# A change to a kernel

A Trainium2 kernel in raw Bass. Each change is traced through the code before it is run; then its result is given, and at the end why.

## The inputs

From the reference program:

~~~python
D_MODEL = 1024
BATCH = 1
SEQ = 512
DEPTH = 1
CHUNK = 64
N_MEM = 256
HEAD_DIM = 64
D_MIX = D_MODEL
FOX_HEADS = D_MIX // 2 // HEAD_DIM
CHK_HEADS = D_MIX // 2 // HEAD_DIM
D_FOX = FOX_HEADS * HEAD_DIM
D_CHK = CHK_HEADS * HEAD_DIM
LEFT_CHUNKS = 8
BAND = (LEFT_CHUNKS + 1) * CHUNK
MAX_REL = 128
N_REL = 2 * MAX_REL + 1
Q_BLOCK = 128
MEM_HEADS = 4
MEM_HEAD_DIM = D_MODEL // MEM_HEADS
D_FF = 4 * D_MODEL
EPS = 1e-6
D_IN = 3 * D_FOX + FOX_HEADS + 3 * D_CHK
D_MIX_2 = D_MODEL
ATT_HEADS = 8
ATT_KV_HEADS = 2
ATT_HEAD_DIM = 64
WINDOW = 128
ATT_BLOCK = 128
GLA_HEADS = 4
GLA_DK = 64
GLA_DV = 128
GLA_GATE_RANK = 16
GLA_TAU = 16.0
GLA_CHUNK = 64
PEER_HEADS = 8
PEER_QDIM = 256
N_KEYS = 128
N_EXPERTS = N_KEYS * N_KEYS
PEER_TOPK = 16
PEER_BLOCK = 128
NORM_EPS = 1e-6
ATT_Q_W = ATT_HEADS * ATT_HEAD_DIM
ATT_KV_W = ATT_KV_HEADS * ATT_HEAD_DIM
GLA_QK_W = GLA_HEADS * GLA_DK
GLA_V_W = GLA_HEADS * GLA_DV
IN_WIDTH = sum(IN_SIZES)
_drawn_inputs = setup_inputs
def setup_inputs(seed=0):
    out = dict(first_inputs(seed))
    for name, value in second_inputs(seed + 1).items():
        if name != "x":
            out[name + "_2"] = value
    return out
def setup_inputs(seed=0):
    import zlib
    import numpy as np
    out = dict(_drawn_inputs(seed))
    spreads = {}
    factors = {'b_ada_2': 6.126,
     'norm1_w_2': 8.0,
     'attn_sinks_2': 8.0,
     'gla_gate_bias_2': 8.0,
     'gla_norm_w_2': 8.0,
     'norm2_w_2': 8.0,
     'peer_wq_2': 7.655,
     'peer_subkeys_2': 7.643,
     'peer_u_2': 8.0,
     'peer_v_2': 7.606,
     'final_norm_w_2': 2.736}
    for name, (base, spread) in spreads.items():
        noise = np.random.default_rng([zlib.crc32(name.encode()), seed]).standard_normal(out[name].shape)
        drawn = base * np.exp(spread * noise) if base else spread * noise
        out[name] = __import__('jax').numpy.asarray(drawn.astype(out[name].dtype))
    for name, factor in factors.items():
        out[name] = (out[name] * factor).astype(out[name].dtype)
    return out
~~~

## The kernel

This version passes the check below. Parts that the changes do not touch are left out, as marked.

~~~python
from contextlib import ExitStack
import numpy as np
import concourse.bass as bass
from concourse import mybir
F32 = mybir.dt.float32
BF16 = mybir.dt.bfloat16
U32 = mybir.dt.uint32
ALU = mybir.AluOpType
ACT = mybir.ActivationFunctionType
AX = mybir.AxisListType
P = 128
TOK = 512
NB = TOK // P
D = 1024
KT = D // P
COLS = 512
EPS = 1e-6
NEG = -1e30
HEADS = 8
HD = 64
SPAN = 64
MAX_REL = 128
REL_W = TOK + P - 1
MEM = 256
MB = MEM // P
MEM_HEADS = 4
MEM_HD = D // MEM_HEADS
FF_T = 4 * D // P
SWA_HEADS = 8
GLA_HEADS = 4
GLA_DV = 128
GLA_RANK = 16
GLA_TAU = 16.0
GLA_HALVES = [1, 2, 4, 8, 16, 32, 64, 128, 256]
PEER_HEADS = 8
TOPK = 16
SLOTS = PEER_HEADS * TOPK
N_KEYS = 128
CAND_PARTS = [(0, 1, 16), (1, 1, 8), (2, 2, 5), (4, 4, 3), (8, 8, 1)]
CAND = sum(na * nb for _, na, nb in CAND_PARTS)
assert all(any(a0 <= a < a0 + na and TOPK // (a + 1) <= nb for a0, na, nb in CAND_PARTS) for a in range(TOPK))
RING = 8
TURNS = SLOTS // RING
QUARTERS = 4
CHUNKS = 2 * QUARTERS
SHARED = range(1, RING, 2)
W_SLOTS = 3
# ... lines 48 to 51 left out
LATE = [("out", 0, i) for i in range(2)] + [("out", 1, i) for i in range(2)]
# ... lines 53 to 56 left out
def late(*event):
    return G_OUT2 + LATE.index(event)
(N_MIX, N_Y, N_MEM, N_MEMPRE, N_MEMY, N_FF, N_ATT2, N_Y2, N_PEER) = range(9)
STATS = {N_MIX: 0, N_Y: 4, N_MEM: 12, N_MEMPRE: 14, N_FF: 18, N_ATT2: 22, N_PEER: 26}
BLOCKS = {N_MIX: 0, N_Y: 4, N_MEM: 8, N_MEMPRE: 10, N_FF: 14, N_ATT2: 18, N_PEER: 22}
(GC_MIX, GC_Y, GC_MEMKV, GC_MEMPRE, GC_FF, GC_ATT2, GC_PEER) = range(7)
U_FOX, U_CHK, U_MEM, U_SWA, U_END = 0, 32, 64, 80, 112
def unit(u):
    if u < U_CHK:
        return "fox", u // NB, u % NB, (u % NB + 1) * P
    if u < U_MEM:
        return "chk", (u - U_CHK) // NB, u % NB, (u % NB + 1) * P
    if u < U_SWA:
        return "mem", (u - U_MEM) // NB, u % NB, MEM
    return "swa", (u - U_SWA) // NB, u % NB, (P if u % NB == 0 else 2 * P)
def build(nc, A, out):
    ctx = ExitStack()
    with ctx:
        def sb(name, shape, dt=F32):
            return ctx.enter_context(nc.sbuf_tensor(name, shape, dt))
        def sem(name):
            return ctx.enter_context(nc.semaphore(name))
        bank = [ctx.enter_context(nc.psum_tensor(f"bank{i}", [P, COLS], F32)) for i in range(8)]
        X = sb("x_res", [P, NB, D])
        XN = sb("x_norm", [P, NB, D])
        HT = sb("h_T", [P, KT, TOK])
        W = sb("weights", [P, W_SLOTS, KT * COLS])
        AREA = sb("area", [P, 16384])
        SCR = sb("scratch", [P, 4096])
        GROW = sb("gain_rows", [P, 2, D])
        GATE = sb("gate_rows", [P, 2, D])
        NWROW = sb("gla_norm_row", [P, COLS])
# ... lines 89 to 115 left out
        def area(lo, n, **dims):
            v = AREA[:, lo:lo + n]
            return v.rearrange("p (a b) -> p a b", **dims) if dims else v
# ... lines 119 to 127 left out
        FH = area(0, 16384, b=TOK)
# ... lines 129 to 138 left out
        left = NWROW[:].rearrange("p (a b) -> p a b", b=N_KEYS)
# ... lines 140 to 148 left out
        def scr(lo, n, dt=None, **dims):
            v = SCR[:, lo:lo + n]
            v = v.bitcast(dt) if dt else v
            return v.rearrange("p (a b) -> p a b", **dims) if dims else v
        topv, topi = scr(0, 256, b=TOPK), scr(256, 256, U32, b=TOPK)
        topf, bestv = scr(512, 64, b=TOPK), scr(576, 128, b=TOPK)
        bestp, bestf, eid = scr(704, 32, U32, b=TOPK), scr(736, 32, b=TOPK), scr(768, 32, b=TOPK)
        gates, expert = scr(800, 128, b=TOPK), scr(928, 256, U32, b=SLOTS)
        hid, wgt = scr(1184, 128), scr(1312, 128)
        hslot, gsum, ginv = scr(1440, 8), scr(1448, 8), scr(1456, 8)
        idx = scr(1464, 16, U32, b=RING)
        iota = scr(1480, CAND)
        cand, candl, cande = (scr(1536 + 2 * CAND * i, 2 * CAND, b=CAND) for i in range(3))
        ring = W[:, 1:3, :].rearrange("p a (b c) -> p (a b) c", c=D)
        onehot = [t[:, 0:TOPK * CAND].rearrange("p (k c) -> p k c", c=CAND)
                  for t in (levelmask[:].rearrange("p a b -> p (a b)"), SCR[:, 2048:3072])]
        acc = SCR[:, 3072:4096]
# ... lines 166 to 171 left out
        row_landed = [sem(f"row_landed{i}") for i in range(RING)]
# ... lines 173 to 186 left out
        wq_landed, sub_done, top_done = map(sem, ("wq_landed", "sub_done", "top_done"))
        gate_in, gate_exp, expert_ready, staged, claimed = map(sem, ("gate_in", "gate_exp", "expert_ready", "staged", "claimed"))
        slot_free = [sem(f"slot_free{i}") for i in range(RING)]
# ... lines 190 to 203 left out
        def used(c):
            if ends[c]:
                return proj_done, sum(ends[:c + 1])
            return w_used, ends[:c + 1].count(0)
        @block.sync
        def _(sp):
            for b in range(NB):
                sp.dma_start(X[:, b, :], A["x"][b]).then_inc(x_landed, 16)
            sp.dma_start(gcol[:], A["gain_cols"]).then_inc(consts_landed, 16)
            sp.dma_start(bfcol[:], A["b_fgt"]).then_inc(consts_landed, 16)
            sp.dma_start(wf[:], A["w_fgt"]).then_inc(consts_landed, 16)
            sp.dma_start(bada[:], A["b_ada"]).then_inc(consts_landed, 16)
            sp.dma_start(gbcol[:], A["gla_gate_bias"]).then_inc(consts_landed, 16)
            sp.dma_start(up[:], A["gla_gate_up"]).then_inc(consts_landed, 16)
            sp.dma_start(sinks[:], A["sinks"].partition_broadcast(P)).then_inc(consts_landed, 16)
            for c in range(C_END):
                if c >= W_SLOTS:
                    sp.wait_ge(*used(c - W_SLOTS))
                sp.dma_start(W[:, c % W_SLOTS, :], chunks[c]).then_inc(w_landed[c % W_SLOTS], 16)
                if c == C_IN + 2:
                    for i in range(2):
                        sp.dma_start(GROW[:, i, :], A["gain_rows"][i].partition_broadcast(P)).then_inc(rows_landed, 16)
                    for i in range(4):
                        sp.dma_start(NWROW[:, i * P:(i + 1) * P], A["gla_norm"].partition_broadcast(P)).then_inc(rows_landed, 16)
                if c == C_IN + 5:
                    sp.wait_ge(y_done, U_MEM)
                    sp.dma_start(MX, A["mem"]).then_inc(mem_landed, 16)
                if c == C_MO:
                    sp.wait_ge(x_ready, NB)
                    sp.dma_start(GROW[:, 0, :], A["gain_rows"][2].partition_broadcast(P)).then_inc(row2_landed, 16)
                if c == C_FF1 + 4:
                    sp.wait_ge(x_ready, 2 * NB)
                    sp.dma_start(GROW[:, 1, :], A["gain_rows"][3].partition_broadcast(P)).then_inc(row3_landed, 16)
            sp.wait_ge(proj_done, G_OUT2)
            sp.dma_start(subT, A["subkeys"]).then_inc(sub_landed, 16)
            sp.wait_ge(go_ready, NB)
            for i in range(4):
                sp.dma_start(wq[:, i, :], A["w_pq"][i]).then_inc(wq_landed, 16)
            for b in range(NB):
                sp.wait_ge(fin_ready, b + 1)
                sp.dma_start(out[b], XN[:, b, :]).then_inc(out_landed, 16)
            sp.wait_ge(out_landed, 16 * NB)
        @block.gpsimd
        def _(pool):
            steps = [0]
            def link(ins):
                steps[0] += 1
                ins.then_inc(pool_step, 1)
                pool.wait_ge(pool_step, steps[0])
# ... lines 253 to 270 left out
            for n, m in enumerate(GLA_HALVES[:7]):
                g = levelmask[:, n + 1, :].rearrange("p (g r) -> p g r", r=2 * m)
                G = P // (2 * m)
# ... lines 274 to 282 left out
            for h in range(HEADS):
                if h >= 2:
                    pool.wait_ge(mx_ready, U_CHK + NB * (h - 1))
                pool.dma_start(relb[:, h % 2, :], bass.AP(A["rel"].tensor, h * REL_W, [[1, P], [1, TOK]])).then_inc(rel_landed[h % 2], 16)
            pool.wait_ge(y_done, U_END)
            def keys(l):
                pool.wait_ge(fade_out, l + 1)
                if l >= 2:
                    pool.wait_ge(ga_done, NB * l)
                pool.tensor_tensor(gk2[:, l % 2], gkT, fade[:, l % 2], ALU.mult).then_inc(gk_ready, 1)
            keys(0)
            keys(1)
            pool.wait_ge(ga_out, NB)
            for l in range(7):
                for b in range(NB):
                    n = NB * l + b
                    pool.wait_ge(ga_masked, n + 1)
                    if l > 0:
                        pool.wait_ge(ga_added, n - NB + 1)
                    pool.tensor_tensor(attd[:, b, :], attd[:, b, :], masked[:, n % 4, :], ALU.add).then_inc(ga_added, 1)
                keys(l + 2)
            pool.wait_ge(y_done, U_END)
            pool.wait_ge(go_ready, NB)
            pool.iota(iota, [[1, CAND]], 0, 0, allow_small_or_imprecise_dtypes=True).then_inc(claimed, 1)
            pool.wait_ge(proj_done, late("out", NB - 1, 1) + 1)
            for b in range(NB):
                for table in range(2):
                    base = TURNS * (2 * b + table)
                    src = A["peer_v"] if table else A["peer_u"]
                    with pool.Fori(0, QUARTERS) as it:
                        pool.wait_ge(expert_ready, it + (QUARTERS * b + 1))
                        for turn in range(4):
                            pool.tensor_copy(idx[:, turn % 2, :], expert[:, b % 2, bass.ds(it * (4 * RING) + turn * RING, RING)]).then_inc(staged, 1)
                            pool.wait_ge(staged, it * 4 + (base + turn + 1))
                            for k in range(RING):
                                pool.wait_ge(slot_free[k], it * 4 + (base + turn + 1))
                                pool.sem_inc(claimed, 1)
                                pool.indirect_dma_start(ring[:, k, :], None, src, bass.IndirectOffsetOnAxis(ap=idx[:, turn % 2, k:k + 1], axis=0)).then_inc(row_landed[k], 16)
        @block.scalar
        def _(act):
            steps = [0]
            def link(ins):
                steps[0] += 1
                ins.then_inc(act_step, 1)
                act.wait_ge(act_step, steps[0])
            def root(i, width):
                act.activation(ssq[:, i:i + 1], ssq[:, i:i + 1], ACT.Sqrt, scale=1.0 / width, bias=epsc[:]).then_inc(ss_ready, 1)
            def squares(n, blocks=None):
                for b in range(NB) if blocks is None else blocks:
                    if n == N_MIX:
                        act.wait_ge(x_landed, 16 * NB)
                    else:
                        done = {N_MEMPRE: 0, N_FF: 1, N_ATT2: 2, N_PEER: 3}[n]
                        act.wait_ge(x_ready, NB * done + b + 1)
                    i = STATS[n] + b
                    link(act.activation(XN[:, b, :], X[:, b, :], ACT.Square, accum_out=ssq[:, i:i + 1]))
                    root(i, D)
            def transposed(n, dst, width, scale, bias=None):
                for k in range(KT):
                    j = KT * n + k
                    act.wait_ge(tp_done, j + 1)
                    src = bank[4 + j % 4][:, 0:width]
                    if scale is None:
                        ins = act.copy(dst[:, k, 0:width], src)
                    elif bias is None:
                        ins = act.activation(dst[:, k, 0:width], src, ACT.Copy, scale=scale[:, k:k + 1])
                    else:
                        ins = act.activation(dst[:, k, 0:width], src, ACT.Identity, scale=scale[:, k:k + 1], bias=bias[:, k:k + 1])
                    ins.then_inc(ht_ready, 1)
            def evac(g, dst, rows=P, width=COLS, scale=1.0, at=None):
                act.wait_ge(proj_done, g + 1)
                src = bank[g % 4 if at is None else at][0:rows, 0:width]
                act.activation(dst, src, ACT.Copy, scale=scale).then_inc(proj_out, 1)
            def evac_post(s, first, banks=None):
                for half in range(2):
                    for b in range(NB):
# ... lines 359 to 362 left out
                        t = psq[:, s, b, half:half + 1]
                        act.activation(src[:], src[:], ACT.Square, accum_out=t).then_inc(proj_out, 1)
                        if half == 1:
                            act.wait_ge(proj_out, g + 1)
# ... lines 367 to 491 left out
            def evac_late(kind, b):
                for i in range(16 if kind == "query" else 2):
# ... lines 494 to 497 left out
                    elif kind == "query":
                        if b > 0 and i % 4 == 0:
                            act.wait_ge(sub_done, QUARTERS * (b - 1) + i // 4 + 1)
                        evac(g, pqT[:, i, :], width=P)
                    else:
# ... lines 503 to 508 left out
            def evac_queries(b):
                evac_late("turn", b)
                evac_late("query", b)
                evac_late("token", b)
            def exponentials(b):
                act.wait_ge(gate_in, b + 1)
                act.activation(gates, gates, ACT.Exp).then_inc(gate_exp, 1)
            def gelus(b):
                act.wait_ge(hid_ready, b + 1)
                act.activation(hid, hid, ACT.Gelu).then_inc(hid_gelu, 1)
            def final_squares(b):
                act.wait_ge(fin_x, b + 1)
                i = 30 + b
                link(act.activation(XN[:, b, :], X[:, b, :], ACT.Square, accum_out=ssq[:, i:i + 1]))
                act.activation(ssq[:, i:i + 1], ssq[:, i:i + 1], ACT.Sqrt, scale=1.0 / D, bias=epsc[:]).then_inc(fin_rms, 1)
# ... lines 524 to 532 left out
            for b in range(NB):
# ... lines 534 to 538 left out
                with act.Fori(0, TURNS) as it:
                    for i, k in enumerate(SHARED):
                        act.wait_ge(slot_free[k], it + (base + 1))
                        act.activation(wdiag[:, i, :], ident[:], ACT.Copy,
                                       scale=wgt[:, bass.ds(it * RING + k, 1)]).then_inc(wdiag_ready, 1)
                if b + 1 < NB:
                    exponentials(b + 1)
# ... lines 546 to 549 left out
        def _(pe):
            def transposes(n, src, blocks):
                for k in range(KT):
                    j = KT * n + k
                    if j >= 4:
                        pe.wait_ge(ht_ready, j - 3)
                    for b in range(blocks):
                        ins = pe.transpose(bank[4 + j % 4][:, b * P:(b + 1) * P], src[:, b, k * P:(k + 1) * P], ident[:])
                    ins.then_inc(tp_done, 1)
            def begin(g, at=None):
                if g >= 4:
                    pe.wait_ge(proj_out, g - 3)
                return bank[g % 4 if at is None else at]
            def arrived(c):
                pe.wait_ge(w_landed[c % W_SLOTS], 16 * (c // W_SLOTS + 1))
                return W[:, c % W_SLOTS, :]
            def tile_T(c, g, x, lo, m, width, wait=None, last=False):
                w, ps = arrived(c), begin(g)
                for k in range(KT):
                    if wait is not None:
                        pe.wait_ge(ht_ready, wait + k + 1)
                    ins = pe.matmul(ps[0:m, 0:width], w[:, k * COLS + lo:k * COLS + lo + m], x[:, k, 0:width],
                                    start=(k == 0), stop=(k == KT - 1))
                ins.then_inc(proj_done, 1)
                return ins
            def tile_tok(c, g, x, b, lo, m, k0=0, at=None, start=True, stop=True):
                w = arrived(c)
                ps = begin(g, at) if start else bank[at]
                for k in range(KT):
                    ins = pe.matmul(ps[:, 0:m], x[:, k0 + k, b * P:(b + 1) * P], w[:, k * COLS + lo:k * COLS + lo + m],
                                    start=(start and k == 0), stop=(stop and k == KT - 1))
                if stop:
                    ins.then_inc(proj_done, 1)
                return ins
# ... lines 584 to 608 left out
                def turn(u):
                    n = unit(u)[3]
                    pe.wait_ge(p_ready, u + 1)
                    if u - 2 >= lo:
                        pe.wait_ge(pt_ready, u - 1)
                    for j in range(n // P):
                        ins = pe.transpose(bank[3 + u % 2][:, j * P:(j + 1) * P], prob[:, u % 3, j * P:(j + 1) * P], ident[:])
                    ins.then_inc(pt_done, 1)
# ... lines 617 to 729 left out
            def pair(k, q, ki, qi, h):
                r = slice((h % 2) * HD, (h % 2 + 1) * HD)
                return k[r, h // 2, ki * P:(ki + 1) * P], q[r, h // 2, qi * P:(qi + 1) * P]
# ... lines 733 to 772 left out
            pe.wait_ge(ht_ready, KT * (N_Y2 + 1))
            def key_scores(b):
                pe.wait_ge(sub_landed, 16)
                for q in range(QUARTERS):
                    pe.wait_ge(proj_out, late("query", b, 4 * q + 3) + 1)
                    if b > 0:
                        pe.wait_ge(top_done, QUARTERS * (b - 1) + q + 1)
                    for s in range(4):
                        ins = pe.matmul(bank[4 + q][:, s * P:(s + 1) * P], pqT[:, 4 * q + s, :], subT[:, 4 * q + s, :],
                                        start=True, stop=True)
                    ins.then_inc(sub_done, 1)
            def add_rows(b):
                base = TURNS * (2 * b + 1)
                def turn(n, first, last):
                    for i, k in enumerate(SHARED):
                        pe.wait_ge(wdiag_ready, n * len(SHARED) + (len(SHARED) * TURNS * b + i + 1))
                        pe.wait_ge(row_landed[k], n * 16 + 16 * (base + 1))
                        for half in range(2):
                            ins = pe.matmul(bank[half][:], wdiag[:, i, :], ring[:, k, half * COLS:(half + 1) * COLS],
                                            start=(first and i == 0), stop=(last and i == len(SHARED) - 1))
                        ins.then_inc(slot_free[k], 1)
                if b > 0:
                    pe.wait_ge(fin_x, b)
                turn(0, True, False)
                with pe.Fori(1, TURNS - 1) as it:
                    turn(it, False, False)
                turn(TURNS - 1, False, True)
            for kind, b, i in LATE:
# ... lines 801 to 806 left out
                if kind == "out":
                    tile_tok(C_OUT2 + i, g, HT, b, 0, COLS)
                elif kind == "turn":
                    pe.wait_ge(xn_ready, BLOCKS[N_PEER] + b + 1)
                    ps = begin(g)
                    for j in range(4):
                        ins = pe.transpose(ps[:, j * P:(j + 1) * P], XN[:, b, (4 * i + j) * P:(4 * i + j + 1) * P], ident[:])
                    ins.then_inc(proj_done, 1)
                elif kind == "query":
                    pe.wait_ge(wq_landed, 64)
                    pe.wait_ge(proj_out, late("turn", b, 1) + 1)
                    ps = begin(g)
                    for k in range(KT):
                        at = k * COLS + (i % 4) * P
                        ins = pe.matmul(ps[:, 0:P], wq[:, i // 4, at:at + P], HT[:, k, b * P:(b + 1) * P], start=(k == 0), stop=(k == KT - 1))
                    ins.then_inc(proj_done, 1)
                else:
                    ps = begin(g)
                    for j in range(4):
                        ins = pe.transpose(ps[:, j * P:(j + 1) * P], HT[:, 4 * i + j, b * P:(b + 1) * P], ident[:])
                    ins.then_inc(proj_done, 1)
                    if i == 1 and b != 2:
                        key_scores(b)
            pe.wait_ge(proj_out, G_OUT2 + len(LATE))
            for b in range(1, NB):
                add_rows(b)
        @block.vector
        def _(dve):
            steps = [0]
            def link(ins):
                steps[0] += 1
                ins.then_inc(dve_step, 1)
                dve.wait_ge(dve_step, steps[0])
            def normed(n, blocks=range(NB)):
                for b in blocks:
                    i = STATS[n] + b
                    dve.wait_ge(ss_ready, i + 1)
                    link(dve.reciprocal(rstd[:, i:i + 1], ssq[:, i:i + 1]))
                    dve.tensor_scalar(XN[:, b, :], X[:, b, :], rstd[:, i:i + 1], None, ALU.mult).then_inc(xn_ready, 1)
            def add_post(s, row, landed, value):
                dve.wait_ge(landed, value)
                for b in range(NB):
                    dve.wait_ge(post_ready, NB * s + b + 1)
                    link(dve.reciprocal(prstd[:, s, b:b + 1], psq[:, s, b, 1:2]))
                    link(dve.scalar_tensor_tensor(out=XN[:, b, :], in0=XN[:, b, :], scalar=prstd[:, s, b:b + 1],
                                                  in1=GROW[:, row, :], op0=ALU.mult, op1=ALU.mult))
                    dve.tensor_tensor(X[:, b, :], X[:, b, :], XN[:, b, :], ALU.add).then_inc(x_ready, 1)
            def head_decays(h):
                dve.tensor_scalar(cposh[h % 2][0:72, :], cpos[0:72, :], headsel[0:72, h:h + 1], None, ALU.mult)
                dve.tensor_scalar(cnegh[h % 2][0:72, :], cneg[0:72, :], headsel[0:72, h:h + 1], None, ALU.mult).then_inc(head_ready, 1)
            def attention(lo, hi):
                for u in range(lo, hi + 3):
                    if u < hi:
# ... lines 860 to 862 left out
                        if kind == "chk":
# ... lines 864 to 868 left out
                            link(dve.tensor_tensor_reduce(out=biased[:, u % 2, 0:n], in0=src, in1=relb[:, h % 2, n - 1::-1],
                                                          scale=1.0, scalar=-3e38, op0=ALU.add, op1=ALU.max, accum_out=mx))
                            dve.tensor_scalar(mx, mx, -1.0, None, ALU.mult).then_inc(mx_ready, 1)
                        elif kind == "swa":
                            link(dve.tensor_reduce(mx, src, AX.X, ALU.max))
                            dve.tensor_scalar(mx, mx, sinks[:, h:h + 1], -1.0, ALU.max, ALU.mult).then_inc(mx_ready, 1)
                        else:
                            dve.tensor_reduce(mx, src, AX.X, ALU.max, negate=True).then_inc(mx_ready, 1)
                        if kind == "fox" and b == 0 and 1 <= h < HEADS - 1:
                            head_decays(h + 1)
                    v = u - 3
                    if v >= lo:
# ... lines 881 to 888 left out
                        dve.tensor_scalar(XN[:, b, at:at + w], bank[5 + v % 2][:, 0:w], rinv[:, v:v + 1], None,
                                          ALU.mult).then_inc(y_done, 1)
            normed(N_MIX)
            dve.wait_ge(c_ready, 1)
            for r in range(48):
                dve.wait_ge(ada_landed[r % 3], 16 * (r // 3 + 1))
                dve.tensor_tensor_reduce(out=ada[:, r % 3, :], in0=ada[:, r % 3, :], in1=crow, scale=1.0, scalar=0.0,
                                         op0=ALU.mult, op1=ALU.add, accum_out=mod[:, r:r + 1]).then_inc(ada_used, 1)
            dve.wait_ge(ada_used, 48)
            dve.wait_ge(consts_landed, 112)
# ... lines 899 to 933 left out
            for b in range(MB):
                i = STATS[N_MEM] + b
                dve.wait_ge(ss_ready, i + 1)
                link(dve.reciprocal(rstd[:, i:i + 1], ssq[:, i:i + 1]))
                dve.tensor_scalar(MX[:, b, :], MX[:, b, :], rstd[:, i:i + 1], None, ALU.mult).then_inc(xn_ready, 1)
            add_post(0, 0, rows_landed, 96)
            normed(N_MEMPRE)
# ... lines 941 to 948 left out
            for j in range(2):
                dve.tensor_tensor_scan(fade[:, 0, j, :], fade[:, 1, 0, :], decay[:, j, :], 0.0, ALU.mult, ALU.add).then_inc(decay_ready, 1)
            dve.wait_ge(decay_ready, 2)
            link(dve.tensor_copy(decay, fade[:, 0]))
            dve.wait_ge(rows_landed, 96)
            for b in range(NB):
                dve.wait_ge(proj_out, G_IN2 + 18 + b + 1)
                dve.tensor_tensor(gg[:, b, :], gg[:, b, :], NWROW[:], ALU.mult).then_inc(gg_ready, 1)
            attention(U_SWA, U_END)
            def fading(l):
                m = GLA_HALVES[l]
                if l >= 2:
                    dve.wait_ge(gk_ready, l - 1)
                    dve.wait_ge(gq_ready, l - 1)
                src = decay.rearrange("p j t -> p (j t)").rearrange("p (g r) -> p g r", r=2 * m)
                f = fade[:, l % 2].rearrange("p j t -> p (j t)")
                dst = f.rearrange("p (g r) -> p g r", r=2 * m)
                link(dve.tensor_tensor(dst, src, src[:, :, m - 1:m].broadcast_to(src.shape), ALU.subtract))
                dve.scalar_tensor_tensor(out=f, in0=f, scalar=-1.0, in1=f, op0=ALU.mult, op1=ALU.max).then_inc(fade_in, 1)
            def queries(l):
                dve.wait_ge(fade_out, l + 1)
                if l >= 2:
                    dve.wait_ge(ga_done, NB * (l - 1) + NB)
                dve.tensor_tensor(gq2[:, l % 2], gqT, fade[:, l % 2], ALU.mult).then_inc(gq_ready, 1)
            fading(0)
            fading(1)
# ... lines 975 to 992 left out
            for b in range(NB):
                dve.wait_ge(go_sq, b + 1)
                dve.tensor_reduce(ssy[:, b, :], masked[:, b, :].rearrange("p (h e) -> p h e", h=GLA_HEADS), AX.X, ALU.add).then_inc(go_ss, 1)
            dve.wait_ge(gg_ready, NB)
            for b in range(NB):
                dve.wait_ge(go_rms, b + 1)
                link(dve.reciprocal(rsy[:, b, :], ssy[:, b, :]))
                for h in range(GLA_HEADS):
                    s = slice(h * GLA_DV, (h + 1) * GLA_DV)
                    ins = dve.scalar_tensor_tensor(out=XN[:, b, COLS + h * GLA_DV:COLS + (h + 1) * GLA_DV], in0=bank[4 + b][:, s],
                                                   scalar=rsy[:, b, h:h + 1], in1=gg[:, b, s], op0=ALU.mult, op1=ALU.mult)
                ins.then_inc(go_ready, 1)
            def add_mixed(b):
                dve.wait_ge(proj_out, late("out", b, 1) + 1)
                link(dve.tensor_tensor(XN[:, b, :], XN[:, b, :], GATE[:, 0, :], ALU.mult))
                dve.tensor_tensor(X[:, b, :], X[:, b, :], XN[:, b, :], ALU.add).then_inc(x_ready, 1)
            for b in range(2):
                add_mixed(b)
                normed(N_PEER, [b])
            def best(vals, pos, src, rest, n):
                for i in range(n):
                    ins = dve.max(vals[:, i, 0:8], src(i))
                link(ins)
                for i in range(n):
                    dve.max_index(pos[:, i, 0:8], vals[:, i, 0:8], src(i))
                    ins = dve.match_replace(rest[:, i, :], vals[:, i, 0:8], src(i), -3e38)
                link(ins)
                for i in range(n):
                    ins = dve.max(vals[:, i, 8:16], rest[:, i, :])
                link(ins)
                for i in range(n):
                    ins = dve.max_index(pos[:, i, 8:16], vals[:, i, 8:16], rest[:, i, :])
                return ins
            def sums(dst, first, second):
                off = 0
                for a0, na, nb in CAND_PARTS:
                    for h in range(2) if na > 1 else (slice(0, 2),):
                        if na > 1:
                            shape = [P, na, nb]
                            to = dst[:, h, off:off + na * nb].rearrange("p (a b) -> p a b", b=nb)
                            ins = dve.tensor_tensor(to, first[:, h, a0:a0 + na, None].broadcast_to(shape),
                                                    second[:, h, None, 0:nb].broadcast_to(shape), ALU.add)
                        else:
                            ins = dve.tensor_tensor(dst[:, :, off:off + nb], second[:, :, 0:nb],
                                                    first[:, :, a0:a0 + 1].broadcast_to([P, 2, nb]), ALU.add)
                    off += na * nb
                return ins
            halves_v = topv.rearrange("p (h s) k -> p s h k", s=2)
            halves_i = topf.rearrange("p (h s) k -> p s h k", s=2)
            def pick_keys(b, q):
                dve.wait_ge(sub_done, QUARTERS * b + q + 1)
                ls = slice(4 * q, 4 * q + 4)
                best(topv[:, ls, :], topi[:, ls, :], lambda i: bank[4 + q][:, i * P:(i + 1) * P], left, 4).then_inc(top_done, 1)
            def pick_experts(b, q):
                dve.wait_ge(top_done, QUARTERS * b + q + 1)
                ls, hs = slice(4 * q, 4 * q + 4), slice(2 * q, 2 * q + 2)
                sums(cand, halves_v[:, 0, hs], halves_v[:, 1, hs])
                link(dve.tensor_copy(topf, topi[:, ls, :]))
                link(dve.tensor_scalar(halves_i[:, 0], halves_i[:, 0], float(N_KEYS), None, ALU.mult))
                link(sums(cande, halves_i[:, 0], halves_i[:, 1]))
                link(best(bestv[:, hs, :], bestp, lambda i: cand[:, i, :], candl, 2))
                link(dve.tensor_copy(bestf, bestp))
                shape = [P, TOPK, CAND]
                for i in range(2):
                    ins = dve.tensor_tensor(onehot[i], iota[:, None, :].broadcast_to(shape),
                                            bestf[:, i, :, None].broadcast_to(shape), ALU.is_equal)
                link(ins)
                for i in range(2):
                    ins = dve.tensor_tensor(onehot[i], onehot[i], cande[:, i, None, :].broadcast_to(shape), ALU.mult)
                link(ins)
                for i in range(2):
                    ins = dve.tensor_reduce(eid[:, i, :], onehot[i], AX.X, ALU.add)
                link(ins)
                dve.tensor_copy(expert[:, b % 2, 2 * TOPK * q:2 * TOPK * (q + 1)].rearrange("p (h k) -> p h k", k=TOPK),
                                eid).then_inc(expert_ready, 1)
                if q == QUARTERS - 1:
                    dve.tensor_tensor(gates, bestv, bestv[:, :, 0:1].broadcast_to([P, PEER_HEADS, TOPK]), ALU.subtract).then_inc(gate_in, 1)
            def hidden(b, c):
                base = TURNS * 2 * b + 2 * c
                with dve.Fori(0, 2) as it:
                    for k in range(RING):
                        dve.wait_ge(row_landed[k], it * 16 + 16 * (base + 1))
                        dve.tensor_tensor_reduce(out=ring[:, k, :], in0=ring[:, k, :], in1=XN[:, b, :], scale=1.0, scalar=0.0,
                                                 op0=ALU.mult, op1=ALU.add, accum_out=hslot[:, k:k + 1]).then_inc(slot_free[k], 1)
                    dve.wait_ge(slot_free[RING - 1], it + (base + 2))
                    dve.tensor_copy(hid[:, bass.ds(it * RING + 2 * RING * c, RING)], hslot).then_inc(hid_copied, 1)
                    dve.wait_ge(hid_copied, it + (TURNS * b + 2 * c + 1))
            def weights(b):
                dve.wait_ge(gate_exp, b + 1)
                link(dve.tensor_reduce(gsum, gates, AX.X, ALU.add))
                link(dve.reciprocal(ginv, gsum))
                dve.tensor_tensor(gates, gates, ginv[:, :, None].broadcast_to([P, PEER_HEADS, TOPK]), ALU.mult)
                if b > 0:
                    dve.wait_ge(fin_x, b)
                link(dve.memset(acc, 0.0))
                dve.wait_ge(hid_gelu, b + 1)
                dve.tensor_tensor(wgt, hid, gates.rearrange("p h k -> p (h k)"), ALU.mult).then_inc(wgt_ready, 1)
                dve.wait_ge(wgt_ready, b + 1)
            def weighted(b, c):
                base = TURNS * (2 * b + 1) + 2 * c
                mine = [k for k in range(RING) if k not in SHARED]
                with dve.Fori(0, 2) as it:
                    for i, k in enumerate(mine):
                        dve.wait_ge(row_landed[k], it * 16 + 16 * (base + 1))
                        dve.wait_ge(slot_free[mine[i - 1]], it + (base + (2 if i else 1)))
                        dve.scalar_tensor_tensor(out=acc, in0=ring[:, k, :], scalar=wgt[:, bass.ds(it * RING + 2 * RING * c + k, 1)],
                                                 in1=acc, op0=ALU.mult, op1=ALU.add).then_inc(slot_free[k], 1)
            def add_experts(b):
                for k in (RING - 1, RING - 2):
                    dve.wait_ge(slot_free[k], TURNS * 2 * (b + 1) + 1)
                for half in range(2):
                    s = slice(half * COLS, (half + 1) * COLS)
                    ins = dve.tensor_tensor(acc[:, s], acc[:, s], bank[half][:], ALU.add)
                link(ins)
                link(dve.tensor_tensor(acc, acc, GATE[:, 1, :], ALU.mult))
                dve.tensor_tensor(X[:, b, :], X[:, b, :], acc, ALU.add).then_inc(fin_x, 1)
            def final_norm(b):
                dve.wait_ge(row3_landed, 16)
                dve.wait_ge(fin_rms, b + 1)
                link(dve.reciprocal(rstd[:, 30 + b:31 + b], ssq[:, 30 + b:31 + b]))
                dve.scalar_tensor_tensor(out=XN[:, b, :], in0=X[:, b, :], scalar=rstd[:, 30 + b:31 + b], in1=GROW[:, 1, :],
                                         op0=ALU.mult, op1=ALU.mult).then_inc(fin_ready, 1)
            dve.wait_ge(claimed, 1)
            for k in range(RING):
                dve.sem_inc(slot_free[k], 1)
            pick_keys(0, 0)
            pick_experts(0, 0)
            for b in range(NB):
                dve.wait_ge(proj_out, late("token", b, 1) + 1)
                for c in range(CHUNKS):
                    if b == 0 and c < CHUNKS - 2:
                        (pick_experts if c % 2 else pick_keys)(0, c // 2 + 1)
                    hidden(b, c)
                    if 0 < b < NB - 1 and c % 2 == 0:
                        pick_keys(b + 1, c // 2)
                    if b == 0 and c in (1, 2):
                        add_mixed(c + 1)
                    if b == 0 and c in (3, 4):
                        normed(N_PEER, [c - 1])
                    if b > 0 and c == 0:
                        final_norm(b - 1)
                dve.sem_inc(hid_ready, 1)
                weights(b)
                for c in range(CHUNKS):
                    if b == 0:
                        (pick_experts if c % 2 else pick_keys)(1, c // 2)
                    elif b < NB - 1 and c % 2 == 0:
                        pick_experts(b + 1, c // 2)
                    weighted(b, c)
                add_experts(b)
            final_norm(NB - 1)
def pack(w):
    k, n = w.shape
    return w.reshape(k // D, KT, P, n // COLS, COLS).transpose(3, 0, 2, 1, 4).reshape(-1, P, KT * COLS)
def column(v, width=P):
    return v.reshape(-1, width).T
def layouts(i):
    w_in, w_in_2 = i["w_in"][0], i["w_in_2"][0]
    nf = HEADS * HD
    a = {}
    a["x"] = i["x"][0].reshape(NB, P, D)
# ... lines 1154 to 1187 left out
def kernel(**inputs):
# ... lines 1189 to 1192 left out
    for name, a in layouts({k: np.asarray(v) for k, v in inputs.items()}).items():
        a = np.ascontiguousarray(a)
        arrays[f"in_{name}"] = a
        args[name] = nc.dram_tensor(f"in_{name}", a.shape, mybir.dt.from_np(a.dtype), kind="ExternalInput").ap()
    out = nc.dram_tensor("out", (NB, P, D), F32, kind="ExternalOutput").ap()
# ... lines 1198 to 1201 left out
~~~

## The check

Each version is built for the chip and then run in the instruction-level simulator with its race detector on. The run must end, and the outputs must be finite and agree with the reference within bounds. A version can fail by a data race, a semaphore race, a deadlock, NaN or inf, wrong values, a read of memory that it has not written, or a refusal by the build. The simulator fills memory that was never written with NaN and refuses most reads of bytes that still belong to an earlier tile.

## Change 1, to the kernel above

~~~diff
--- before.py
+++ after.py
@@ -1009,14 +1009,15 @@
             for b in range(2):
                 add_mixed(b)
                 normed(N_PEER, [b])
-            def best(vals, pos, src, rest, n):
+            def best_half(vals, pos, src, rest, n):
                 for i in range(n):
                     ins = dve.max(vals[:, i, 0:8], src(i))
                 link(ins)
                 for i in range(n):
                     dve.max_index(pos[:, i, 0:8], vals[:, i, 0:8], src(i))
                     ins = dve.match_replace(rest[:, i, :], vals[:, i, 0:8], src(i), -3e38)
-                link(ins)
+                return ins
+            def other_half(vals, pos, rest, n):
                 for i in range(n):
                     ins = dve.max(vals[:, i, 8:16], rest[:, i, :])
                 link(ins)
@@ -1039,34 +1040,38 @@
                 return ins
             halves_v = topv.rearrange("p (h s) k -> p s h k", s=2)
             halves_i = topf.rearrange("p (h s) k -> p s h k", s=2)
-            def pick_keys(b, q):
-                dve.wait_ge(sub_done, QUARTERS * b + q + 1)
-                ls = slice(4 * q, 4 * q + 4)
-                best(topv[:, ls, :], topi[:, ls, :], lambda i: bank[4 + q][:, i * P:(i + 1) * P], left, 4).then_inc(top_done, 1)
-            def pick_experts(b, q):
-                dve.wait_ge(top_done, QUARTERS * b + q + 1)
+            def pick(b, q, step):
                 ls, hs = slice(4 * q, 4 * q + 4), slice(2 * q, 2 * q + 2)
-                sums(cand, halves_v[:, 0, hs], halves_v[:, 1, hs])
-                link(dve.tensor_copy(topf, topi[:, ls, :]))
-                link(dve.tensor_scalar(halves_i[:, 0], halves_i[:, 0], float(N_KEYS), None, ALU.mult))
-                link(sums(cande, halves_i[:, 0], halves_i[:, 1]))
-                link(best(bestv[:, hs, :], bestp, lambda i: cand[:, i, :], candl, 2))
-                link(dve.tensor_copy(bestf, bestp))
-                shape = [P, TOPK, CAND]
-                for i in range(2):
-                    ins = dve.tensor_tensor(onehot[i], iota[:, None, :].broadcast_to(shape),
-                                            bestf[:, i, :, None].broadcast_to(shape), ALU.is_equal)
-                link(ins)
-                for i in range(2):
-                    ins = dve.tensor_tensor(onehot[i], onehot[i], cande[:, i, None, :].broadcast_to(shape), ALU.mult)
-                link(ins)
-                for i in range(2):
-                    ins = dve.tensor_reduce(eid[:, i, :], onehot[i], AX.X, ALU.add)
-                link(ins)
-                dve.tensor_copy(expert[:, b % 2, 2 * TOPK * q:2 * TOPK * (q + 1)].rearrange("p (h k) -> p h k", k=TOPK),
-                                eid).then_inc(expert_ready, 1)
-                if q == QUARTERS - 1:
-                    dve.tensor_tensor(gates, bestv, bestv[:, :, 0:1].broadcast_to([P, PEER_HEADS, TOPK]), ALU.subtract).then_inc(gate_in, 1)
+                if step == 0:
+                    dve.wait_ge(sub_done, QUARTERS * b + q + 1)
+                    link(best_half(topv[:, ls, :], topi[:, ls, :], lambda i: bank[4 + q][:, i * P:(i + 1) * P], left, 4))
+                elif step == 1:
+                    other_half(topv[:, ls, :], topi[:, ls, :], left, 4).then_inc(top_done, 1)
+                    dve.wait_ge(top_done, QUARTERS * b + q + 1)
+                elif step == 2:
+                    sums(cand, halves_v[:, 0, hs], halves_v[:, 1, hs])
+                    link(dve.tensor_copy(topf, topi[:, ls, :]))
+                    link(dve.tensor_scalar(halves_i[:, 0], halves_i[:, 0], float(N_KEYS), None, ALU.mult))
+                    link(sums(cande, halves_i[:, 0], halves_i[:, 1]))
+                    link(best_half(bestv[:, hs, :], bestp, lambda i: cand[:, i, :], candl, 2))
+                    link(other_half(bestv[:, hs, :], bestp, candl, 2))
+                    link(dve.tensor_copy(bestf, bestp))
+                else:
+                    shape = [P, TOPK, CAND]
+                    for i in range(2):
+                        ins = dve.tensor_tensor(onehot[i], iota[:, None, :].broadcast_to(shape),
+                                                bestf[:, i, :, None].broadcast_to(shape), ALU.is_equal)
+                    link(ins)
+                    for i in range(2):
+                        ins = dve.tensor_tensor(onehot[i], onehot[i], cande[:, i, None, :].broadcast_to(shape), ALU.mult)
+                    link(ins)
+                    for i in range(2):
+                        ins = dve.tensor_reduce(eid[:, i, :], onehot[i], AX.X, ALU.add)
+                    link(ins)
+                    dve.tensor_copy(expert[:, b % 2, 2 * TOPK * q:2 * TOPK * (q + 1)].rearrange("p (h k) -> p h k", k=TOPK),
+                                    eid).then_inc(expert_ready, 1)
+                    if q == QUARTERS - 1:
+                        dve.tensor_tensor(gates, bestv, bestv[:, :, 0:1].broadcast_to([P, PEER_HEADS, TOPK]), ALU.subtract).then_inc(gate_in, 1)
             def hidden(b, c):
                 base = TURNS * 2 * b + 2 * c
                 with dve.Fori(0, 2) as it:
@@ -1077,7 +1082,7 @@
                     dve.wait_ge(slot_free[RING - 1], it + (base + 2))
                     dve.tensor_copy(hid[:, bass.ds(it * RING + 2 * RING * c, RING)], hslot).then_inc(hid_copied, 1)
                     dve.wait_ge(hid_copied, it + (TURNS * b + 2 * c + 1))
-            def weights(b):
+            def prepare(b):
                 dve.wait_ge(gate_exp, b + 1)
                 link(dve.tensor_reduce(gsum, gates, AX.X, ALU.add))
                 link(dve.reciprocal(ginv, gsum))
@@ -1085,18 +1090,18 @@
                 if b > 0:
                     dve.wait_ge(fin_x, b)
                 link(dve.memset(acc, 0.0))
+            def weights(b):
                 dve.wait_ge(hid_gelu, b + 1)
                 dve.tensor_tensor(wgt, hid, gates.rearrange("p h k -> p (h k)"), ALU.mult).then_inc(wgt_ready, 1)
                 dve.wait_ge(wgt_ready, b + 1)
-            def weighted(b, c):
-                base = TURNS * (2 * b + 1) + 2 * c
+            def weighted(b, t):
+                base = TURNS * (2 * b + 1)
                 mine = [k for k in range(RING) if k not in SHARED]
-                with dve.Fori(0, 2) as it:
-                    for i, k in enumerate(mine):
-                        dve.wait_ge(row_landed[k], it * 16 + 16 * (base + 1))
-                        dve.wait_ge(slot_free[mine[i - 1]], it + (base + (2 if i else 1)))
-                        dve.scalar_tensor_tensor(out=acc, in0=ring[:, k, :], scalar=wgt[:, bass.ds(it * RING + 2 * RING * c + k, 1)],
-                                                 in1=acc, op0=ALU.mult, op1=ALU.add).then_inc(slot_free[k], 1)
+                for i, k in enumerate(mine):
+                    dve.wait_ge(row_landed[k], t * 16 + 16 * (base + 1))
+                    dve.wait_ge(slot_free[mine[i - 1]], t + (base + (2 if i else 1)))
+                    dve.scalar_tensor_tensor(out=acc, in0=ring[:, k, :], scalar=wgt[:, bass.ds(t * RING + k, 1)],
+                                             in1=acc, op0=ALU.mult, op1=ALU.add).then_inc(slot_free[k], 1)
             def add_experts(b):
                 for k in (RING - 1, RING - 2):
                     dve.wait_ge(slot_free[k], TURNS * 2 * (b + 1) + 1)
@@ -1115,16 +1120,17 @@
             dve.wait_ge(claimed, 1)
             for k in range(RING):
                 dve.sem_inc(slot_free[k], 1)
-            pick_keys(0, 0)
-            pick_experts(0, 0)
+            for step in range(4):
+                pick(0, 0, step)
             for b in range(NB):
                 dve.wait_ge(proj_out, late("token", b, 1) + 1)
                 for c in range(CHUNKS):
                     if b == 0 and c < CHUNKS - 2:
-                        (pick_experts if c % 2 else pick_keys)(0, c // 2 + 1)
+                        for step in range(2):
+                            pick(0, c // 2 + 1, 2 * (c % 2) + step)
+                    if c == CHUNKS - 1:
+                        prepare(b)
                     hidden(b, c)
-                    if 0 < b < NB - 1 and c % 2 == 0:
-                        pick_keys(b + 1, c // 2)
                     if b == 0 and c in (1, 2):
                         add_mixed(c + 1)
                     if b == 0 and c in (3, 4):
@@ -1133,12 +1139,13 @@
                         final_norm(b - 1)
                 dve.sem_inc(hid_ready, 1)
                 weights(b)
-                for c in range(CHUNKS):
-                    if b == 0:
-                        (pick_experts if c % 2 else pick_keys)(1, c // 2)
-                    elif b < NB - 1 and c % 2 == 0:
-                        pick_experts(b + 1, c // 2)
-                    weighted(b, c)
+                if b + 1 < NB:
+                    for t in range(TURNS):
+                        weighted(b, t)
+                        pick(b + 1, t // 4, t % 4)
+                else:
+                    with dve.Fori(0, TURNS) as it:
+                        weighted(b, it)
                 add_experts(b)
             final_norm(NB - 1)
 def pack(w):
~~~

### Trace

**Step 1. The hunks.**
- `best` becomes `best_half` (first eight, index, replace) and `other_half` (last eight). Same operands.
- `pick_keys` and `pick_experts` become `pick(b, q, step)`. It touches, among others, banks 4 to 7, `topv`, `topi`, `left`, `cand*`, `onehot`, `eid`, `expert`, `gates`, and semaphores `sub_done`, `top_done`, `expert_ready`, `gate_in`.
- `weights` is split. `prepare(b)` holds the `gate_exp` wait, the softmax scaling and the `acc` memset. `weights(b)` keeps the `hid_gelu` wait and `wgt`.
- `weighted(b, t)` now does one turn, with `t` an integer or a loop variable.
- The prologue runs `pick(0, 0, 0..3)`.
- The hidden loop has `prepare(b)` at c=7 and loses `pick_keys(b + 1, c // 2)` for b=1 and 2.
- The weighted loop is unrolled to 16 turns for b<3, with `pick(b + 1, t // 4, t % 4)` after each. Block 3 uses a device loop.
- Nothing changes on the tensor, pool, scalar or sync queues.

**Step 2. Does splitting `best` lose an order?**
The old middle `link(ins)` stood between the `match_replace` writes and the second `max`. In step 0 of `pick` the call is wrapped as `link(best_half(...))`, and in step 2 likewise. The Trainium skill (VectorE page) says a read after write on the same engine needs a semaphore. `link` supplies it on the last instruction of a strict FIFO queue, so the second `max` reads finished `rest` data. Step 1 ends with `top_done` and an explicit wait, replacing the wait that opened `pick_experts`. Closed.

**Step 3. Scratch between steps.**
`topv` and `topi` live from step 0 to step 2, `left` from step 0 to step 1, and `bestf` and `cande` from step 2 to step 3. Between them comes `weighted`, which writes only `acc`. `acc` is `SCR[:, 3072:4096]`. `CAND` is 16+8+10+12+8 = 54, so `onehot[1]` covers 864 words from 2048 and ends at 2912. No overlap. `cand` and its two companions cover 3 × 108 words from 1536, ending at 1860. Nothing collides.

**Step 4. `prepare(b)` moved before `hidden(b, 7)`.**
Is `gates` ready for b=0? `pick(0, 3, 3)` runs at c=5, where c//2+1 = 3 and 2·1+1 = 3, and increments `gate_in`. `prepare(0)` at c=7 waits `gate_exp` 1. The scalar engine's first exponential sits in left-out lines, so its place before `gelus(0)` cannot be seen. For b≥1, `exponentials(b + 1)` is printed right after the diagonal loop of block b, ahead of any later gelu.
`gates` for b+1 is written by `pick(b + 1, 3, 3)` at t=15, after `wgt_ready` was waited for. The memset of `acc` waits for `fin_x` b, the last user of the old sum. These are ordered.

**Step 5. Does one turn of `weighted` keep the old numbers?**
Old base was 16(2b+1)+2c with `it` 0 or 1. New is 16(2b+1)+t. At b=0, t=0: `row_landed[0]` ≥ 272, `slot_free[6]` ≥ 17. At t=7: `row_landed` ≥ 384. At t=15: ≥ 512. The `wgt` column t·8+k equals the old it·8+16c+k. The counts agree, and integers are legal there.

**Step 6. Block 0 against the tensor queue.**
`key_scores(1)` waits `top_done` 1 to 4, which come from `pick(0, q, 1)` in the prologue and the hidden phase. It supplies `sub_done` 5 to 8. The first new pick is `pick(1, 0, 0)` after `weighted(0, 0)`, and step 1 gives `top_done` 5 after t=1.
`key_scores(2)` and `add_rows(0)` are called in left-out lines (801 to 806 are the only gap in that loop). In the old order, `weighted(0, 0)` had two turns needing freed shared slots, while `top_done` stood at 5 at most. A `key_scores(2)` that needs 8 therefore cannot have preceded `add_rows(0)`. After all 16 turns `top_done` is 8, so block 0 can finish.

**Step 7. Who now waits for the keys of block 2?**
The tensor queue has `if i == 1 and b != 2: key_scores(b)` inside `for kind, b, i in LATE`. So `key_scores(3)` is issued with token tile 3. It contains `pe.wait_ge(top_done, QUARTERS * (b - 1) + q + 1)`, which is 9, 10, 11, 12 for q = 0 to 3. Only after that loop come the lines `pe.wait_ge(proj_out, G_OUT2 + len(LATE))` and `for b in range(1, NB): add_rows(b)`. The queue thus cannot begin `add_rows(1)` until `top_done` reaches 12.

**Step 8. Where does `top_done` 9 come from?**
Picks of blocks 0 and 1 give 8. Before, `pick_keys(2, 0)` ran after `hidden(1, 0)`, and the four were issued by c=6, with no need of block 1's diagonal matmuls. That call is removed. Now the ninth increment is in `pick(2, 0, 1)`, issued after `weighted(1, 1)`; the twelfth is in `pick(2, 3, 1)`, after `weighted(1, 13)`.

**Step 9. Can `weighted(1, 1)` finish with `add_rows(1)` unstarted?**
Table 1 of block 1 has pool base 16·3 = 48.
- Turn 0: pool waits `slot_free[k]` ≥ 49. Each has 1 from the seed, plus 16·3 from block 0 and `hidden(1)`, so 49. All eight gathers go out.
- `weighted(1, 0)`: the vector queue frees slots 0, 2, 4, 6, so each becomes 50. Slots 1, 3, 5, 7 stay at 49, since only `ins.then_inc(slot_free[k], 1)` in `add_rows(1)` can raise them.
- `pick(2, 0, 0)` needs `sub_done` ≥ 9 from `key_scores(2)`, which needs `top_done` 5 to 8 only. It can pass and adds nothing to `top_done`.
- Turn 1: pool passes k=0 (50 ≥ 50) and gathers. For k=1 it waits `slot_free[1]` ≥ 50 and stops at 49. Gathers are issued in k order, so slot 2 is never refilled.
- `weighted(1, 1)`: k=0 waits `row_landed[0]` ≥ 16+16·49 = 800, which arrives. k=2 waits `row_landed[2]` ≥ 800. It has 784 and stops.

**Step 10. Is there a way round the circle?**
Vector waits for `row_landed[2]` from pool. Pool waits for `slot_free[1]` from the tensor queue. That queue stands in `key_scores(3)` at `top_done` ≥ 9. Vector would issue that increment after the instruction on which it stands. The scalar queue prepares diagonals and does not raise `slot_free`. If the tensor queue is held even earlier, `add_rows(1)` is still behind, so timing cannot help. Left-out lines inside the loop do not move the printed call for b=3 or the printed `range(1, NB)`.

**Step 11. Remaining places.**
The blocks 2 and 3 paths are never reached. `final_norm(0)` runs after `hidden(1, 0)` as before. All operand forms are old ones, so nothing suggests a build refusal.

**Step 12. Weighing.**
The ordering moves in block 0 close on their links and waits; the one unseen point is the place of the first exponential, and a fault there would also be a hang. The circle in block 1 is certain on every schedule: removing the early key picks makes block 2's `top_done` depend on turns that need `add_rows(1)`, queued behind the wait for it. The forecast is that the run stops in block 1, at the second weighted turn.

Verdict before the run: it deadlocks (chance of passing: 3 in 100).

### Result

The version deadlocked.

~~~text
DeadlockException: Deadlock detected!
simulate(): machine quiescent with 21 timeline(s) still parked — deadlock:
  Core 0: PE waits for DVE, DVE waits for PL, PL waits for PE.
  The program has branches, so an instruction said to be still to come may never run.
  Core 0: PE is stuck at I-8435 (Matmult, kernel.py:781): top_done (Sem169) is 8 and must be >= 9. DVE I-11861 (MaxIndex, kernel.py:1025) would add 1, but comes 13 instructions after I-11845, where DVE is stuck; 7 more instructions would add to it.
  Core 0: DVE is stuck at I-11845 (EventSemaphore, just before kernel.py:1103): row_landed2 (Sem118) is 784 and must be >= 800. PL I-1147 (DMACopy, kernel.py:320) adds 16 on each pass of its loop, and PL is stuck in that loop at I-1189; 19 more instructions would add to it.
  Core 0: PL is stuck at I-1189 (EventSemaphore, just before kernel.py:320): slot_free1 (Sem176) is 49 and must be >= 50. PE I-8462 (Matmult, kernel.py:791) would add 1, but comes 22 instructions after I-8435, where PE is stuck; 24 more instructions would add to it.
  Core 0: SP is stuck at I-160 (DMACopy, kernel.py:244): fin_ready (Sem190) is 1 and must be >= 2. DVE I-12350 (TensorSc
~~~

## Trying a fix

Steps 7 to 9 found this circle: PE needs top_done 9 and has 8, DVE needs row_landed2 800 and has 784, PL needs slot_free1 50 and has 49. key_scores(3) has to follow add_rows(1) and precede add_rows(2), which leaves the new picks untouched.

~~~diff
--- before.py
+++ after.py
@@ -826,8 +826,10 @@
                         ins = pe.transpose(ps[:, j * P:(j + 1) * P], HT[:, 4 * i + j, b * P:(b + 1) * P], ident[:])
                     ins.then_inc(proj_done, 1)
-                    if i == 1 and b != 2:
+                    if i == 1 and b < 2:
                         key_scores(b)
             pe.wait_ge(proj_out, G_OUT2 + len(LATE))
             for b in range(1, NB):
+                if b == 2:
+                    key_scores(3)
                 add_rows(b)
         @block.vector
~~~

add_rows(1) can now free the odd slots, so block 1's picks raise top_done to 12. key_scores(3) then supplies sub_done 13 to 16 before add_rows(2), as pick(3, 0, 0) needs after weighted(2, 0). Query copies for block 3 need only sub_done 12. Banks 4 to 7 keep their top_done waits. The remaining risk is a left-out reuse of pqT or subT, or a fault in the unreached blocks 2 and 3; both look unlikely. Chance of passing: 90 in 100.

The patched version passed the check.

The run confirms that the circle is gone and that blocks 2 and 3 finish; the patched version was not run on a chip. The patch cures the fault and keeps the new picks, but `key_scores(3)` no longer precedes `add_rows(1)`. The fix's "has to follow add_rows(1) and precede add_rows(2)" is too strict: a call after turn 13 of block 1, or after turn 0 of `add_rows(2)`, also fits the waits.

## Why change 1 failed

The rule comes from the code: an in-order queue cannot reach an instruction that would satisfy the wait it stands on. The tensor lines are those of the passing kernel. There, `pick_keys(b + 1, c // 2)` in the hidden phase took `top_done` to 12 before block 1's weighted phase. A chip would hang too: the Trainium skill (Debugging Trainium Hangs) names an unsatisfiable set of semaphore waits as a cause.

The trace in hindsight. The forecast was right. Steps 7 to 10 decided it, and they hold.

Step 6 inferred the place of `key_scores(2)` and `add_rows(0)` from left-out lines, and step 4 left open where the first exponential stands. The stop in block 1 with `fin_ready` at 1 settles both doubts as far as hanging goes: block 0 finished. Step 3 names only `weighted` as coming between the steps. In block 0 `hidden` also comes between step 1 and step 2, with `add_mixed` or `normed` after some chunks; in the scratch `hidden` writes only `hslot` and `hid`, which overlap none of those ranges. The conclusions of steps 2 and 3, on the links and the scratch overlap, agree with the patched version, which keeps that vector code and passed.

To carry over. When work that raises a semaphore is moved later on one engine, list every wait on that semaphore in the other queues, and check that no instruction queued behind a wait that needs the moved increment is itself needed before that increment can be reached.
